# A change to a kernel

A Trainium2 kernel in raw Bass. Each change is traced through the code before it is run; then its result is given, and at the end why.

## The inputs

From the reference program:

~~~python
D_MODEL = 1024
BATCH = 1
SEQ = 2048
DEPTH = 1
DEC_BATCH = 8
DEC_SEQ = 4
PAST_LEN = 4096
PAGE_SIZE = 128
HEAD_DIM = 64
D_MIX = D_MODEL
C_RWKV = D_MIX // 2
C_ATT = D_MIX - C_RWKV
H_RWKV = C_RWKV // HEAD_DIM
H_ATT = C_ATT // HEAD_DIM
R_DECAY = 64
R_ICLR = 64
R_GATE = 128
GN_EPS = 64e-5
NORM_EPS = 1e-6
DILATED_CONFIGS = ((128, 1), (512, 4), (2048, 16))
WINDOW_MAX = max(w for w, _ in DILATED_CONFIGS)
N_GROUPS = 4
EXPERTS_PER_GROUP = 8
N_EXPERTS = N_GROUPS * EXPERTS_PER_GROUP
TOP_K_INNER = 2
D_EXPERT = 512
EXPERT_BLOCK = 128
NEG_INF = -1e30
kernel_name = 'hybrid_rwkv7_dilated_attn_hmoe_step'
~~~

The reference program's inputs, by name, type and shape:

~~~text
x_prompt: float32 [1, 2048, 1024]
x_sample: float32 [8, 4, 1024]
state_rwkv: float32 [1, 8, 8, 64, 64]
state_shift: float32 [1, 8, 1024]
cache_att_k: float32 [1, 8, 2048, 8, 64]
cache_att_v: float32 [1, 8, 2048, 8, 64]
norm_mix_g: float32 [1, 1024]
w_in: float32 [1, 1024, 3072]
rwkv_mu_rkv: float32 [1, 3, 512]
rwkv_mu_wag: float32 [1, 3, 1024]
rwkv_w0: float32 [1, 512]
rwkv_w1: float32 [1, 1024, 64]
rwkv_w2: float32 [1, 64, 512]
rwkv_a0: float32 [1, 512]
rwkv_a1: float32 [1, 1024, 64]
rwkv_a2: float32 [1, 64, 512]
rwkv_g1: float32 [1, 1024, 128]
rwkv_g2: float32 [1, 128, 512]
rwkv_k_k: float32 [1, 512]
rwkv_k_a: float32 [1, 512]
rwkv_r_k: float32 [1, 8, 64]
rwkv_ln_w: float32 [1, 512]
rwkv_ln_b: float32 [1, 512]
w_out: float32 [1, 1024, 1024]
norm_ffn_g: float32 [1, 1024]
router_group_w: float32 [1, 1024, 4]
router_group_b: float32 [1, 4]
router_expert_w: float32 [1, 1024, 32]
router_expert_b: float32 [1, 32]
expert_w1: float32 [1, 32, 1024, 512]
expert_w3: float32 [1, 32, 1024, 512]
expert_w2: float32 [1, 32, 512, 1024]
norm_final_g: float32 [1024]
~~~

## The kernel

This version passes the check below. Parts that the changes do not touch are left out, as marked.

~~~python
from contextlib import ExitStack
import math
import numpy as np
import concourse.bass as bass
from concourse import mybir
F32 = mybir.dt.float32
I32 = mybir.dt.int32
ALU = mybir.AluOpType
ACT = mybir.ActivationFunctionType
AX = mybir.AxisListType
P = 128
D = 1024
KT = D // P
H = 8
DH = 64
C = H * DH
# ... lines 17 to 19 left out
CH = 64
CW = 256
TT = CW // P
MR, MK, MV, KA, A0, K_K, R_K, LN_W, LN_B = range(9)
FT = 5 * P + 2
def projection(nc, x_p, x_s, shift_s, g_mix, w_in, mu_wag, w1, a1, g1, w2, a2, g2, w0, cols_in, consts,
# ... lines 26 to 31 left out
    NP = TP // TT
    JOBS = 20
    DECAY = math.exp(-0.5)
    with ExitStack() as ctx:
        sb = lambda n, s: ctx.enter_context(nc.sbuf_tensor(f"proj_{n}", s, F32))
        ps = lambda n: ctx.enter_context(nc.psum_tensor(f"proj_{n}", [P, 512], F32))
        sem = lambda n: ctx.enter_context(nc.semaphore(f"proj_{n}"))
        two = lambda n, s: [sb(f"{n}{j}", s) for j in range(2)]
        W = sb("w", [P, KT, 6 * C])
# ... lines 41 to 47 left out
        X, XN = two("x", [P, D]), sb("xn", [P, D])
        N4 = two("n4", [P, 4])
        XT = two("xt", [P, KT, CW + 1])
        DF, MX = two("diff", [P, CW]), two("mixed", [P, 3, CW])
        LTW, LTA, LTG = sb("ltw", [DH + 1, CW]), sb("lta", [P, CW]), sb("ltg", [P, CW])
        Z = sb("z", [P, TT, C])
        EV = two("ev", [P, CW])
        R, K, A, SQ, KH, RK, KK = (sb(n, [P, CW]) for n in ("r", "k", "a", "sq", "kh", "rk", "kk"))
        GG = two("gg", [P, CW])
# ... lines 57 to 59 left out
        GB = two("gb", [P, TT, 2, P])
        Q = two("q", [P, CW])
        O = sb("o", [P, C])
        x_ps, ag_ps, c_ps = ps("x_ps"), ps("ag_ps"), ps("c_ps")
        main_ps = [ps(f"main_ps{j}") for j in range(3)]
        lz_ps = [ps(f"lz_ps{j}") for j in range(2)]
# ... lines 66 to 87 left out
        blk = ctx.enter_context(nc.Block())
        width = lambda n: CW if n < NP else WS
        chunk_tiles = lambda n: range(TT * n, TT * n + TT) if n < NP else range(TP, TP + 1)
        halves = lambda n: 2 * TT if n < NP else 2
# ... lines 92 to 109 left out
        grown = lambda n: EX1[:, :, 1:CH + 1].rearrange("p (t c) k -> p t c k", c=2)
# ... lines 111 to 122 left out
        def _(sp):
# ... lines 124 to 155 left out
            sp.dma_start(gb[:], g_mix.rearrange("(a d) -> a d", a=1).broadcast_to([P, D])).then_inc(id_in, 16)
# ... lines 157 to 161 left out
            sp.dma_start(W[:, :, C:2 * C], weights[:, :, C:2 * C]).then_inc(w_in_sem[1], 16)
# ... lines 163 to 167 left out
            for j in (0, 2):
                sp.dma_start(W[:, :, j * C:(j + 1) * C], weights[:, :, j * C:(j + 1) * C]).then_inc(w_in_sem[j], 16)
            load_next(2)
            for j in (3, 4, 5):
                sp.dma_start(W[:, :, j * C:(j + 1) * C], weights[:, :, j * C:(j + 1) * C]).then_inc(w_in_sem[j], 16)
# ... lines 173 to 222 left out
        def _(pe):
# ... lines 224 to 246 left out
            def channels(n, kind, m):
# ... lines 248 to 251 left out
                for k in range(KT):
                    last = mm(out[:, 0:w + 1], W[:, k, kind * C + m * P:kind * C + (m + 1) * P], XT[n % 2][:, k, 0:w + 1], start=(k == 0), stop=(k == KT - 1))
                last.then_inc(filled, 1)
            def sample_turn(i, part, bank, at, m):
                return nc.tensor.transpose(bank[:, at + 1:at + 1 + WS], PAIRS[i][part, m * P:(m + 1) * P], ident[part, part])
# ... lines 257 to 288 left out
            def sample_pair(i):
                out = begin_job(pair_job(i))
                for k in range(KT):
                    for part, j in zip((upper, lower), ((1, 0), (2, 3), (4, 5))[i]):
                        last = mm(out[part, :], XT[NP % 2][:, k, 1:WS + 1], W[:, k, j * C:(j + 1) * C], start=(k == 0), stop=(k == KT - 1), skip_group_check=True)
                last.then_inc(filled, 1)
            def queries(n, i):
# ... lines 296 to 298 left out
                for k in range(KT):
                    last = mm(out[:, 0:CW], W[:, k, 3 * C + i * P:3 * C + (i + 1) * P], XT[n % 2][:, k, 1:CW + 1], start=(k == 0), stop=(k == KT - 1))
                last.then_inc(filled, 1)
            def rows(n, i):
# ... lines 303 to 306 left out
                for k in range(KT):
                    last = mm(out[:], XT[n % 2][:, k, 1 + i // 2 * P:1 + (i // 2 + 1) * P], W[:, k, j * C:(j + 1) * C], start=(k == 0), stop=(k == KT - 1))
# ... lines 309 to 345 left out
            for n in range(NP):
                pe.wait_ge(xt_copied, copies_before(n) + copies_of(n))
                pe.wait_ge(carried, n + 1)
                for m in range(4):
# ... lines 350 to 358 left out
                    if m < halves(n + 1):
# ... lines 360 to 384 left out
        def _(a):
# ... lines 386 to 396 left out
            def turn_copy(t, half):
# ... lines 398 to 403 left out
                if t < TP:
                    tt = t % TT
                    nc.scalar.copy(XT[n % 2][:, ks, 1 + tt * P:1 + (tt + 1) * P], x_ps[:].rearrange("p (k t) -> p k t", k=4)).then_inc(xt_copied, 1)
                else:
                    src = x_ps[:].rearrange("p (k t) -> p k t", k=4)
                    dst = XT[n % 2][:, ks, 1:WS + 1].rearrange("p k (b j) -> p k b j", j=SQ1)
                    nc.scalar.copy(dst[:, :, :, 1:SQ1], src[:, :, 0:TS].rearrange("p k (b j) -> p k b j", j=SJ)).then_inc(xt_copied, 1)
                    nc.scalar.copy(dst[:, :, :, 0], src[:, :, TS:TS + SB]).then_inc(xt_copied, 1)
            def low_act(n):
# ... lines 413 to 421 left out
                nc.scalar.copy(LTA[DH:P, 0:w], lz_ps[0][DH:P, 0:w]).then_inc(low_ready, 1)
# ... lines 423 to 439 left out
            def rates(n, m):
# ... lines 441 to 448 left out
                nc.scalar.copy(GG[u % 2][:, 0:w], ag_ps[:, CW:CW + w])
# ... lines 450 to 458 left out
            def exponents(n, m):
# ... lines 460 to 468 left out
                nc.scalar.copy(decay_of(n, m), EX1[:, :, CH].rearrange("p (t c) -> p t c", c=2)).then_inc(pc_copied, 1)
            def norm_roots(n, m):
# ... lines 471 to 474 left out
                nc.scalar.sqrt(KK[:, 0:width(n)], c_ps[:, 0:width(n)]).then_inc(root, 1)
            def sample_rate_acts():
# ... lines 477 to 484 left out
                nc.scalar.copy(GG[0][:, 0:SW], ag_ps[:, CW:CW + SW])
# ... lines 486 to 511 left out
            def sample_exponents():
# ... lines 513 to 517 left out
                nc.scalar.copy(sample_decay, EXS[:, 1:SW + 1].rearrange("p (b j) -> p b j", j=SQ1)[:, :, SQ1 - 1]).then_inc(pc_copied, 1)
            def sample_roots():
                a.wait_ge(kk_done, 4 * NP + 1)
                a.wait_ge(units, 4 * NP)
                nc.scalar.sqrt(KK[:, 0:SW], c_ps[:, SW:2 * SW]).then_inc(root, 1)
# ... lines 523 to 535 left out
            for n in range(NP):
                for m in range(4):
# ... lines 538 to 547 left out
                    if m < halves(n + 1):
# ... lines 549 to 568 left out
        def _(v):
# ... lines 570 to 620 left out
            def recurrence_rows(n, m):
# ... lines 622 to 624 left out
                v.tensor_tensor(unit_of(n, m, 1), tok(R), grown(n), ALU.mult)
                v.wait_ge(root, u + 1)
                v.tensor_scalar(KK[:, 0:w], KK[:, 0:w], 1e-12, None, ALU.max).then_inc(bound, 1)
                v.tensor_tensor(unit_of(n, m, 3), tok(KH), tok(EX2), ALU.mult)
                v.wait_ge(bound, u + 1)
                v.reciprocal(KK[:, 0:w], KK[:, 0:w]).then_inc(inverse, 1)
                v.wait_ge(inverse, u + 1)
                stt(KK[:, 0:w], K[:, 0:w], col(K_K, m), KK[:, 0:w], ALU.mult, ALU.mult).then_inc(unit, 1)
                v.wait_ge(unit, u + 1)
                stt(unit_of(n, m, 0), tok(KK), -1.0, grown_before(n), ALU.mult, ALU.mult).then_inc(a_done, 1)
                v.wait_ge(a_done, u + 1)
                v.tensor_tensor(KK[:, 0:w], KK[:, 0:w], A[:, 0:w], ALU.mult).then_inc(kka, 1)
                v.wait_ge(kka, u + 1)
                v.tensor_tensor(unit_of(n, m, 2), tok(KK), tok(EX2), ALU.mult).then_inc(units, 1)
# ... lines 639 to 682 left out
            def sample_recurrence_rows():
# ... lines 684 to 689 left out
                v.tensor_scalar(KK[:, 0:SW], KK[:, 0:SW], 1e-12, None, ALU.max).then_inc(bound, 1)
                v.wait_ge(bound, u + 1)
                v.reciprocal(KK[:, 0:SW], KK[:, 0:SW]).then_inc(inverse, 1)
                v.wait_ge(inverse, u + 1)
                for m in range(4):
                    last = stt(own(KK, m), own(K, m), col(K_K, m), own(KK, m), ALU.mult, ALU.mult)
                last.then_inc(unit, 1)
                v.wait_ge(unit, u + 1)
                stt(sample_unit(0), tok(KK), -1.0, tok(EXS), ALU.mult, ALU.mult).then_inc(a_done, 1)
                v.wait_ge(a_done, u + 1)
                v.tensor_tensor(KK[:, 0:SW], KK[:, 0:SW], A[:, 0:SW], ALU.mult).then_inc(kka, 1)
                v.wait_ge(kka, u + 1)
                v.tensor_tensor(sample_unit(2), tok(KK), tok(EX2), ALU.mult).then_inc(units, 1)
# ... lines 703 to 762 left out
SHORT = 2
# ... lines 764 to 777 left out
def rwkv_chunks(nc, ft_p, sample_feat, sample_decay, y_p, y_s, cons, first_F, cons_ld, feat_ld, state_p_out, state_in, state_s_out, zero_rows, zeros_stored,
                next_X, next_QT, next_ident, next_mask, k_in, qt, ident_in, mask_in, next_x_ld, next_q_ld, next_c_in):
    U32 = mybir.dt.uint32
    NP = ft_p.shape[0]
# ... lines 782 to 784 left out
    NL = LEVELS - 1
    ZB = zero_rows.shape[0] // P
    levels_of = lambda i: NL if i < NP else SHORT - 1
    base = lambda i: NL * min(i, NP) + (SHORT - 1) * max(0, i - NP)
    with ExitStack() as ctx:
        sb = lambda n, s: ctx.enter_context(nc.sbuf_tensor(f"rwkv_{n}", s, F32))
        ps = lambda n: ctx.enter_context(nc.psum_tensor(f"rwkv_{n}", [P, 512], F32))
        sem = lambda n: ctx.enter_context(nc.semaphore(f"rwkv_{n}"))
        ring = lambda n, s, k: [sb(f"{n}{j}", s) for j in range(k)]
        two = lambda n: [sem(f"{n}{j}") for j in range(2)]
        ident = cons[:, 0:P]
        eyes, b_mask, k_mask = (cons[:, (1 + j) * P:(2 + j) * P] for j in range(3))
        level = lambda l: cons[:, (4 + l) * P:(5 + l) * P]
        U = ring("u", [P, 5, H, DH], 3)
        F = first_F + [sb(f"feat{j}", [P, 4, FT]) for j in range(1, 4)]
# ... lines 800 to 806 stand in the diff
        S = ring("s", [P, 4, DH], 2)
# ... lines 808 to 814 stand in the diff
        c_in = cons_ld
        f_ld = feat_ld + [sem(f"features_loaded{j}") for j in range(1, 4)]
        turned, u_copied, zero_set = sem("turned"), sem("rows_copied"), sem("zero_set")
# ... lines 818 to 824 stand in the diff
        y_begun, y_done, y_copied = sem("y_begun"), sem("y_done"), sem("y_copied")
        y_st = two("y_stored")
        s_turned, s_copied, s_st = sem("state_turned"), sem("state_copied"), sem("state_stored")
# ... lines 828 to 833 stand in the diff
        feature = lambda n, e, q, j, c: F[n % 4][part(e), q, j * P + c * CH:j * P + (c + 1) * CH]
        blk = ctx.enter_context(nc.Block())
        @blk.sync
        def _(sp):
            def load(n):
                sp.dma_start(F[n % 4][:], ft_p[n]).then_inc(f_ld[n % 4], 16)
            def load_state(m):
                for c in range(2):
                    sp.dma_start(NAT[m % 2][part(c), :].rearrange("v (h k) -> v h k", h=H), state_in[2 * m + c].rearrange("h v k -> v h k")).then_inc(nat_ld[m % 2], 16)
            def store_state(m):
                sp.wait_ge(so_copied, m + 1)
                for c in range(2):
                    sp.dma_start(state_s_out[2 * m + c].rearrange("h v k -> v h k"), SN[m % 2][part(c), :].rearrange("v (h k) -> v h k", h=H)).then_inc(sn_st[m % 2], 16)
# ... lines 847 to 850 left out
            for n in range(NT):
                sp.wait_ge(y_copied, n + 1)
# ... lines 853 to 879 left out
        def _(g):
# ... lines 881 to 889 left out
            for n in range(NT):
                if n >= NP:
                    spread(n)
                if n >= 3:
                    for j in range(2):
                        g.wait_ge(hg_done[j], n - 2)
                nc.gpsimd.tensor_copy(T[n % 3][:], wide(eyes, H)).then_inc(t_init, 1)
                if n == 0:
                    nc.gpsimd.memset(zero[:], 0.0).then_inc(zero_set, 1)
                    g.wait_ge(zero_set, 1)
                for j in range(ZB * n // NT, ZB * (n + 1) // NT):
                    g.dma_start(zero_rows[j * P:(j + 1) * P, :], zero[:]).then_inc(zeros_stored, 16)
            g.wait_ge(zeros_stored, 16 * ZB)
        @blk.tensor
# ... lines 904 to 932 stand in the diff
                        pe.wait_ge(f_ld[n % 4], 16 * (n // 4 + 1))
                    else:
                        pe.wait_ge(f_spread, n - NP + 1)
                    if n >= 1:
                        pe.wait_ge(c_copied, n)
                        pe.wait_ge(t0, 3 * n)
                    if n > NP:
                        pe.wait_ge(si_copied, n - NP)
                else:
                    pe.wait_ge(u_copied, 4 * n + 2)
                for b in range(2):
                    j = (0, 2, 3, 4)[2 * half + b]
                    for q in range(4):
                        last = nc.tensor.transpose(head_ps[b][:, q * P:(q + 1) * P], F[n % 4][:, q, j * P:(j + 1) * P], ident)
                    last.then_inc(turned, 1)
            def products(n, j):
                for q in range(4):
                    for e in range(2):
                        for c in range(2):
                            last = mm(head_ps[e][part(c), q * P:(q + 1) * P], feature(n, e, q, j, c), F[n % 4][part(e), q, 0:2 * P].rearrange("p (j t) -> p j t", j=2)[:, :, part(c)],
                                      start=True, stop=True, skip_group_check=True)
                return last
            def b_products(n):
                pe.wait_ge(u_copied, 4 * n + 4)
                products(n, 2).then_inc(b_done, 1)
            def k_products(n):
                pe.wait_ge(b_masked, 2 * n + 2)
                products(n, 3).then_inc(k_done, 1)
            def n_products(n):
                pe.wait_ge(k_masked, 2 * n + 2)
                for q in range(4):
                    for e in range(2):
                        for c in range(2):
                            last = mm(head_ps[e][part(c), q * DH:(q + 1) * DH], feature(n, e, q, 0, c), feature(n, e, q, 2, c),
                                      start=True, stop=True, skip_group_check=True)
                last.then_inc(n_done, 1)
            def values(n):
# ... lines 970 to 988 stand in the diff
                u, x = U[n % 3], HG[n % 2]
                for g in range(2):
                    pe.wait_ge(hg_copied[g], n + 1)
                for q in range(4):
                    for e in range(2):
                        for c in range(2):
                            h = 2 * q + e
                            mm(tail_ps[c][part(e), q * P:q * P + DH], x[part(c), h, 0:DH], NB[n % 3][part(c), h, DH:P], start=True, stop=True, skip_group_check=True)
                    for e in range(2):
                        for c in range(2):
                            h = 2 * q + e
                            mm(tail_ps[c][part(e), q * P + DH:(q + 1) * P], x[part(c), h, 0:DH], u[part(c), 1, h, :], start=True, stop=True, skip_group_check=True)
# ... lines 1001 to 1005 left out
                for q in range(4):
                    for e in range(2):
                        for c in range(2):
                            h = 2 * q + e
                            mm(state_ps[c][part(e), q * DH:(q + 1) * DH], u[part(c), 1, h, :], x[part(c), h, DH:P], start=(q == 0), stop=False, skip_group_check=True)
                for q in range(4):
                    for e in range(2):
                        for c in range(2):
                            h = 2 * q + e
                            last = mm(state_ps[c][part(e), q * DH:(q + 1) * DH], u[part(c), 2, h, :], u[part(c), 3, h, :], start=False, stop=False, skip_group_check=True)
                last.then_inc(qm_done, 1)
            def y_inside(n):
                u, x = U[n % 3], HG[n % 2]
                pe.wait_ge(qm_ready, n + 1)
                for q in range(4):
                    for e in range(2):
                        for c in range(2):
                            h = 2 * q + e
                            mm(tail_ps[e][part(c), q * DH:(q + 1) * DH], NB[n % 3][part(c), h, DH:P], x[part(c), h, DH:P], start=(q == 0), stop=False, skip_group_check=True)
                for q in range(4):
                    for e in range(2):
                        for c in range(2):
                            h = 2 * q + e
                            last = mm(tail_ps[e][part(c), q * DH:(q + 1) * DH], KK[n % 3][part(c), h, DH:P], u[part(c), 3, h, :], start=False, stop=False, skip_group_check=True)
                last.then_inc(y_begun, 1)
            def entering(n, c, e, q):
                return S[c][part(e), q, :] if n < NP else SI[n % 2][part(e), q, c, :]
            def given(m):
                n = NP + m
                pe.wait_ge(nat_ld[m % 2], 32 * (m // 2 + 1))
                pe.wait_ge(t0, 3 * n + 2)
                for q in range(4):
                    last = nc.tensor.transpose(head_ps[1][:, q * P:(q + 1) * P], NAT[m % 2][:, q * P:(q + 1) * P], ident)
                last.then_inc(si_turned, 1)
            def final(m):
                n = NP + m
                pe.wait_ge(s_ready[1], n + 1)
                for q in range(4):
                    last = mm(state_ps[0][:, q * P:(q + 1) * P], SO[m % 2][:, q].rearrange("p c v -> p (c v)"), ident, start=True, stop=True, skip_group_check=True)
                last.then_inc(so_turned, 1)
            def step(n, c):
# ... lines 1047 to 1055 left out
                for q in range(4):
                    for e in range(2):
                        h = 2 * q + e
                        last_y = mm(tail_ps[e][part(c), q * DH:(q + 1) * DH], QM[c][part(e), q, 0:DH], entering(n, c, e, q), start=False, stop=(q == 3), skip_group_check=True)
                for q in range(4):
                    for e in range(2):
                        last = mm(state_ps[c][part(e), q * DH:(q + 1) * DH], QM[c][part(e), q, DH:P], entering(n, c, e, q), start=False, stop=(q == 3), skip_group_check=True)
# ... lines 1063 to 1066 left out
            for i in range(-1, NT + 1):
                levels, head, tail = 0 <= i < NT, i + 1 < NT, i >= 1
                longer = 0 <= i < NP
                if levels:
                    w(i, 1)
                if head:
# ... lines 1073 to 1077 left out
                if tail:
                    hg(i - 1)
                if longer:
                    w(i, 2)
                if head:
                    turn(i + 1, 1)
                if longer:
                    grow(i, 2)
                if tail:
                    parts(i - 1)
                if longer:
                    w(i, 3)
                if head:
                    b_products(i + 1)
                if longer:
                    grow(i, 3)
                if tail:
                    y_inside(i - 1)
                if longer:
                    w(i, 4)
                if head:
                    k_products(i + 1)
                if longer:
# ... lines 1101 to 1116 stand in the diff
            for q in range(4):
                last = mm(head_ps[0][0:DH, q * P:(q + 1) * P], S[0][:, q, :], ident, start=True, stop=True, skip_group_check=True)
            last.then_inc(s_turned, 1)
# ... lines 1120 to 1135 stand in the diff
                    nc.scalar.copy(HG[n % 2][:, 4 * g:4 * g + 4, :].rearrange("p h k -> p (h k)"), tail_ps[g][:]).then_inc(hg_copied[g], 1)
            def y_copy(n):
                a.wait_ge(y_done, n + 1)
                if n >= 2:
                    a.wait_ge(y_st[n % 2], 16 * (n // 2))
                y = Y[n % 2][:].rearrange("p (q e k) -> p e q k", q=4, e=2)
                for e in range(2):
                    last = nc.scalar.copy(y[:, e], four(tail_ps[e][:, 0:256]))
                last.then_inc(y_copied, 1)
            def c_copy(n):
                a.wait_ge(c_done, n + 1)
                nc.scalar.copy(U[n % 3][:, 4].rearrange("p h k -> p (h k)"), head_ps[0][:]).then_inc(c_copied, 1)
            def given_copy(m):
                a.wait_ge(si_turned, m + 1)
                nc.scalar.copy(SI[(NP + m) % 2][:].rearrange("p q c v -> p (q c v)"), head_ps[1][:]).then_inc(si_copied, 1)
            def final_copy(m):
# ... lines 1152 to 1154 left out
                nc.scalar.copy(SN[m % 2][:], state_ps[0][:]).then_inc(so_copied, 1)
            for i in range(-1, NT + 1):
                levels, head, tail = 0 <= i < NT, i + 1 < NT, i >= 1
                longer = 0 <= i < NP
                if levels:
                    w_copy(i, 1)
                if i - 2 >= NP:
                    final_copy(i - 2 - NP)
                if head:
                    rows(i + 1, 0)
                if tail:
                    hg_copy(i - 1)
                if longer:
                    w_copy(i, 2)
                if head:
                    rows(i + 1, 1)
                if longer:
# ... lines 1172 to 1181 stand in the diff
            a.wait_ge(s_turned, 1)
# ... lines 1183 to 1192 stand in the diff
            def begin(n):
                v.wait_ge(n_done, n + 1)
# ... lines 1195 to 1201 stand in the diff
                    v.wait_ge(s_done[1], n)
                for c in range(2):
                    x = four(tail_ps[c][:])
                    v.tensor_tensor(QM[c][:, :, 0:DH], x[:, :, 0:DH], F[n % 4][:, :, P + c * CH:P + (c + 1) * CH], ALU.add)
                    last = v.tensor_tensor(QM[c][:, :, DH:P], x[:, :, DH:P], wide(eyes[:, 0:DH], 4), ALU.add)
                last.then_inc(qm_ready, 1)
            def state(n, c):
                v.wait_ge(s_done[c], n + 1)
                if n >= NP + 2:
                    v.wait_ge(so_turned, n - NP - 1)
                after = S[1 - c][:] if n < NP else SO[n % 2][:, :, c, :]
                v.tensor_tensor(after, four(state_ps[c][:, 0:256]), F[n % 4][:, :, 5 * P + c:5 * P + c + 1].broadcast_to([P, 4, DH]), ALU.mult).then_inc(s_ready[c], 1)
            v.memset(S[0][:], 0.0).then_inc(s_clear, 1)
            v.wait_ge(c_in, 16)
            for i in range(-1, NT + 1):
# ... lines 1217 to 1252 stand in the diff
T = 4
NQ = 3 * T * H
NT = 9
def attention(nc, X, QT, ident, mask, spare, x_ld, q_ld, c_in, k_in, v_in, qkv_s, cache_k, cache_v, masks_s, o_out, m_out, os_out, ms_out):
    S = k_in.shape[0]
    TP = S // P
    QP = S // 4
    blocks = [(c, d, r, b) for c, d in ((0, 1), (1, 4), (2, 16)) for r in range(d) for b in range(TP // d)]
    NBK = len(blocks)
    NU = 2 * NBK
    NV, NX, NO, NSC = 5, len(X), 3, 3
    B, N = cache_k.shape[0], cache_k.shape[1]
    at_new, first_at, period = 7, 13, 8
    at = lambda b: first_at + period * b
    with ExitStack() as ctx:
        sb = lambda n, s: ctx.enter_context(nc.sbuf_tensor(f"att_{n}", s, F32))
        ps = lambda n: ctx.enter_context(nc.psum_tensor(f"att_{n}", [P, 512], F32))
        sem = lambda n: ctx.enter_context(nc.semaphore(f"att_{n}"))
        ring = lambda n, s, k: [sb(f"{n}{j}", s) for j in range(k)]
        KT = sb("kt", [P, 4, S])
        V = ring("v", [P, H, VW], NV)
        SC = ring("sc", [P, 4, 2 * P], NSC)
        PT = ring("pt", [P, 4, 2, P], 2)
        NM = sb("nm", [P, NBK, H])
        O = ring("o", [P, H, VW], NO)
        s_ps = [[ps(f"s_ps{k}_{e}") for e in range(2)] for k in range(2)]
        t_ps = [ps(f"t_ps{j}") for j in range(2)]
        o_ps = [ps(f"o_ps{j}") for j in range(2)]
# ... lines 1281 to 1291 left out
        SQ = ring("s_q", [P, T, C], 2)
# ... lines 1293 to 1297 left out
        SX, PR, ML = sb("s_sx", [NQ, P + T]), sb("s_p", [NQ, P + T]), ring("s_ml", [NQ, 2], 2)
        PB, PN = sb("s_pb", [P, NQ]), sb("s_pn", [T, NQ])
        OM, OS = sb("s_om", [NQ, C]), ring("s_o", [NQ, VW], 2)
# ... lines 1301 to 1307 left out
        blk = ctx.enter_context(nc.Block())
        first = lambda u: blocks[u // 2][3] == 0
        k_from = lambda u: P if first(u) else 0
        four = lambda x: x.rearrange("p (q k) -> p q k", q=4)
        @blk.sync
        def _(sp):
# ... lines 1314 to 1329 left out
            def load_sample_q(b):
                rows = qkv_s[b * T:(b + 1) * T, 0:C]
                sp.dma_start(SQ[b % 2][:], rows.rearrange("(o t) k -> o t k", o=1).broadcast_to([P, T, C])).then_inc(sq_ld[b % 2], 16)
# ... lines 1333 to 1356 left out
            for n in range(NBK):
# ... lines 1358 to 1361 left out
                if n == 0:
                    for b in range(B):
                        rows = qkv_s[b * T:(b + 1) * T, 0:C]
                        sp.dma_start(PRD[0][b * T:(b + 1) * T], rows.rearrange("(o t) k -> o t k", o=1).broadcast_to([T, T, C])).then_inc(sn_ld, 16)
# ... lines 1366 to 1385 left out
        def _(g):
# ... lines 1387 to 1389 left out
            wide = lambda x, p: x.rearrange("p (o k) -> p o k", o=1).broadcast_to([p, T, C])
            def product(b, g):
# ... lines 1392 to 1401 left out
                keys = wide(SK[:, 0, :], P) if g == 0 else SK[:, key_group(g), :]
                nc.gpsimd.tensor_tensor(PRD[i % 2], keys, SQ[b % 2][:], ALU.mult).then_inc(s_prod, 1)
            def by_tile(b):
# ... lines 1405 to 1409 left out
                nc.gpsimd.tensor_tensor(LM[:], PB[:].rearrange("p (o q) -> p o q", o=1).broadcast_to([P, NT, NQ]), tile_of, ALU.mult).then_inc(s_lm, 1)
# ... lines 1411 to 1413 left out
            nc.gpsimd.tensor_tensor(PRD[1][0:B * T], wide(KNA, B * T), PRD[0][0:B * T], ALU.mult).then_inc(s_new, 1)
# ... lines 1415 to 1529 left out
        def _(a):
            def k_copy(t):
                a.wait_ge(x_turned, t + 1)
                nc.scalar.copy(KT[:, :, t * P:(t + 1) * P], four(t_ps[1][:])).then_inc(k_copied, 1)
            def exps(u):
                n, half = u // 2, u % 2
                k0 = k_from(u)
                for hl in range(4):
                    a.wait_ge(masked, 4 * u + hl + 1)
                    nc.scalar.activation(SC[u % NSC][:, hl, k0:], SC[u % NSC][:, hl, k0:], ACT.Exp, bias=NM[:, n, 4 * half + hl:4 * half + hl + 1], scale=-1.0).then_inc(exped, 1)
            def p_copy(u):
# ... lines 1541 to 1543 left out
                k0 = k_from(u)
                nc.scalar.copy(PT[u % 2][:, 0:2].rearrange("p a k q -> p a (k q)")[:, :, k0:], t_ps[0][:].rearrange("p (a k) -> p a k", a=2)[:, :, k0:]).then_inc(p_low, 1)
            def o_copy(u):
# ... lines 1547 to 1550 left out
                nc.scalar.copy(O[n % NO][:, 4 * half:4 * half + 4, :].rearrange("p h k -> p (h k)"), o_ps[u % 2][:, 0:4 * VW]).then_inc(o_copied, 1)
            def load_sample_q(b):
# ... lines 1553 to 1555 left out
                a.dma_start(SQ[b % 2][:], rows.rearrange("(o t) k -> o t k", o=1).broadcast_to([P, T, C])).then_inc(sq_ld[b % 2], 16)
# ... lines 1557 to 1610 left out
        def _(v):
            def mask_min(u):
                n, half = u // 2, u % 2
                k0 = k_from(u)
# ... lines 1615 to 1617 left out
                for hl in range(4):
                    pl, e = hl // 2, hl % 2
                    v.tensor_tensor_reduce(SC[u % NSC][:, hl, k0:], s_ps[u % 2][e][:, pl * 2 * P + k0:(pl + 1) * 2 * P], mask[:, k0:], 1.0, 3e38,
                                           ALU.add, ALU.min, NM[:, n, 4 * half + hl:4 * half + hl + 1]).then_inc(masked, 1)
            def p_copy(u):
# ... lines 1623 to 1625 left out
                k0 = k_from(u)
                v.tensor_copy(PT[u % 2][:, 2:4].rearrange("p a k q -> p a (k q)")[:, :, k0:], t_ps[1][:].rearrange("p (a k) -> p a k", a=2)[:, :, k0:]).then_inc(p_high, 1)
# ... lines 1628 to 1633 left out
            def mask_new():
                v.wait_ge(s_in, 16)
                v.wait_ge(s_new_sum, 1)
                v.scalar_tensor_tensor(SNM[:].rearrange("p (c q) -> p c q", c=3), SN[:].rearrange("p (o q) -> p o q", o=1).broadcast_to([B * T, 3, T * H]),
# ... lines 1638 to 1701 left out
def sample_masks():
# ... lines 1703 to 1709 left out
    sel = np.broadcast_to((np.arange(NT)[:, None] == tile[None]).reshape(1, -1), (P, NT * NQ))
# ... lines 1711 to 1714 left out
E = 32
FAR = 1e30
def router_consts():
    i = np.arange(P)
    row = lambda n: np.broadcast_to((np.arange(n) - n).astype(np.float32), (P, n))
    return np.ascontiguousarray(np.concatenate([np.eye(P), i[:, None] < i[None, :], np.ones((P, P)), row(G), row(E)], 1).astype(np.float32))
def output_projection(nc, groups, w_out, g_ffn, router_w, router_b, consts, HH, hn_out, OH, RG, SLOT, BT, next_consts, next_consts_in, next_c_in):
# ... lines 1722 to 1725 left out
    NB = 3
    with ExitStack() as ctx:
        sb = lambda n, s, d=F32: ctx.enter_context(nc.sbuf_tensor(f"out_{n}", s, d))
        ps = lambda n: ctx.enter_context(nc.psum_tensor(f"out_{n}", [P, 512], F32))
        sem = lambda n: ctx.enter_context(nc.semaphore(f"out_{n}"))
        W = sb("w", [P, KT, D])
# ... lines 1732 to 1737 left out
        ring = lambda n, s, k: [sb(f"{n}{j}", s) for j in range(k)]
        Y, GT = ring("y", [P, C], NB), ring("gt", [P, 4, 2, P], NB)
        O3, M3 = ring("o3", [P, 3, H, VW], NB), ring("m3", [P, 3, H], NB)
        HN = ring("hn", [P, D], NB)
        CAT, CT = ring("cat", [P, D], 2), ring("ct", [P, KT, P], 2)
        HT = sb("ht", [P, KT, P])
        YSQ, XSQ = ring("ysq", [P, C], 2), sb("xsq", [P, D])
        S8, E3, L3, N1 = ring("s8", [P, 6, H], 2), ring("e3", [P, 3, H], 2), ring("l3", [P, 3, H], 2), ring("n1", [P, 4], 2)
        M8 = ring("m8", [P, 4, H], 2)
# ... lines 1747 to 1752 left out
        cat_ps = [ps(f"cat_ps{j}") for j in range(2)]
        proj_ps = [ps(f"proj_ps{j}") for j in range(2)]
        hn_ps = [ps(f"hn_ps{j}") for j in range(2)]
        lg_ps = ps("lg_ps")
# ... lines 1757 to 1785 left out
        for i, (t0, t1) in enumerate(batches):
# ... lines 1787 to 1790 left out
            for t in range(t0 + 1, t1 + 1):
# ... lines 1792 to 1797 left out
        over = lambda x, n, k: x.rearrange("p (h o) -> p h o", o=1).broadcast_to([x.shape[0], n, k])
# ... lines 1799 to 1801 left out
        blk = ctx.enter_context(nc.Block())
        @blk.sync
        def _(sp):
            row = lambda x, n: x.rearrange("(a d) -> a d", a=1).broadcast_to([P, n])
# ... lines 1806 to 1869 left out
        def _(v):
            def unit_rows(t):
# ... lines 1872 to 1882 left out
                v.tensor_tensor(E3[s][:], M8[s][:, 1:2, :].broadcast_to([P, 3, H]), M3[j][:], ALU.subtract).then_inc(och, 1)
            def merge_weights(t):
# ... lines 1885 to 1896 left out
                v.tensor_tensor(E3[s][:], E3[s][:], M8[s][:, 3:4, :].broadcast_to([P, 3, H]), ALU.mult).then_inc(och, 1)
# ... lines 1898 to 1947 left out
            def route_pick(i, piece):
                t0, t1 = batches[i]
                n = t1 - t0
                lg, le = LGG[:, t0:t1, :], LGE[:, t0:t1, :]
                g4, e32, oh1, oh2 = (lambda k: G4[:, k, t0:t1, :]), (lambda k: E32[:, k, t0:t1, :]), OH[:, t0:t1, 0, :], OH[:, t0:t1, 1, :]
                r1 = lambda k: R1[:, k, t0:t1]
                each = lambda x, m: x.rearrange("p (t o) -> p t o", o=1).broadcast_to([P, n, m])
                all_g = iota_g.rearrange("p (o k) -> p o k", o=1).broadcast_to([P, n, G])
                all_e = iota_e.rearrange("p (o k) -> p o k", o=1).broadcast_to([P, n, E])
# ... lines 1957 to 2012 left out
                if piece == 3:
                    if i == 0:
# ... lines 2015 to 2019 left out
                        v.tensor_tensor(RG[:, t0:t1, 0], r1(3), r1(9), ALU.mult).then_inc(rch, 1)
                        ready("gate2")
                        v.tensor_tensor(RG[:, t0:t1, 1], RG[:, t0:t1, 0], r1(7), ALU.mult).then_inc(rch, 1)
# ... lines 2023 to 2030 left out
                    v.tensor_tensor(BOTH[:, t0:t1, :], oh1, oh2, ALU.add).then_inc(rch, 1)
                    for t in range(t0 + 1, t1 + 1):
                        ready(f"before{t}")
                        v.tensor_tensor(PX[:, t, :], PX[:, t - 1, :], BOTH[:, t - 1, :], ALU.add).then_inc(rch, 1)
            def last_differences():
                t0, t1 = batches[1]
                each = lambda x, m: x.rearrange("p (t o) -> p t o", o=1).broadcast_to([P, t1 - t0, m])
                v.tensor_tensor(G4[:, 1, t0:t1, :], LGG[:, t0:t1, :], each(R1[:, 0, t0:t1], G), ALU.subtract)
                v.tensor_tensor(R1[:, 6, t0:t1], R1[:, 5, t0:t1], R1[:, 4, t0:t1], ALU.subtract).then_inc(gate_less, 1)
            def last_sums():
                t0, t1 = batches[1]
                v.wait_ge(gate_exps, 1)
                v.tensor_scalar(R1[:, 8, t0:t1], R1[:, 7, t0:t1], 1.0, None, ALU.add)
                v.tensor_reduce(R1[:, 2, t0:t1], G4[:, 0, t0:t1, :], AX.X, ALU.add).then_inc(gate_chain, 1)
                v.wait_ge(gate_chain, 1)
                v.tensor_tensor(R1[:, 9, t0:t1], R1[:, 2, t0:t1], R1[:, 8, t0:t1], ALU.mult).then_inc(gate_chain, 1)
            def last_gates():
                t0, t1 = batches[1]
                v.wait_ge(gate_chain, 2)
                v.reciprocal(RG[:, t0:t1, 0], R1[:, 9, t0:t1]).then_inc(gate_chain, 1)
                v.wait_ge(gate_chain, 3)
                v.tensor_tensor(RG[:, t0:t1, 1], RG[:, t0:t1, 0], R1[:, 7, t0:t1], ALU.mult).then_inc(gate_chain, 1)
# ... lines 2053 to 2086 left out
            CNT, PRE, BASE, BLOCKS = E32[:, 0, 0, :], E32[:, 0, 1:3, :], E32[:, 0, 3, :], E32[:, 0, 4, :]
# ... lines 2088 to 2110 left out
            base = lambda t: BASE.rearrange("p (o e) -> p o e", o=1).broadcast_to([P, t, E])
            v.tensor_tensor(E32[:, 1, 0:TP, :], hn_ps[1][:].rearrange("p (t e) -> p t e", e=E), base(TP), ALU.add)
# ... lines 2113 to 2119 left out
        def _(a):
# ... lines 2121 to 2128 left out
            def cat_copy(t):
# ... lines 2130 to 2133 left out
                nc.scalar.copy(CT[s][:, 4:8, :].rearrange("p k t -> p (k t)"), cat_ps[1][:]).then_inc(cat_copied, 1)
# ... lines 2135 to 2147 left out
            def hn_copy(t):
# ... lines 2149 to 2151 left out
                for j in range(2):
                    last = nc.scalar.copy(HT[:, 4 * j:4 * j + 4, :].rearrange("p k t -> p (k t)"), hn_ps[j][:])
# ... lines 2154 to 2163 left out
            for j in range(2):
                cols = slice(512 * j, 512 * (j + 1))
                nc.scalar.dma_start(W[:, :, cols], w_out.rearrange("(k p) n -> p k n", p=P)[:, :, cols]).then_inc(w_in[j], 16)
# ... lines 2167 to 2197 left out
        def _(pe):
# ... lines 2199 to 2252 left out
            wide = lambda x: x.rearrange("p t e -> p (t e)")
# ... lines 2254 to 2273 left out
def dispatch(nc, cn, c_in, SLOT, IDX, w1, w3, W1, W3, loaded):
# ... lines 2275 to 2277 left out
    with ExitStack() as ctx:
        sb = lambda n, s, d=F32: ctx.enter_context(nc.sbuf_tensor(f"disp_{n}", s, d))
        sem = lambda n: ctx.enter_context(nc.semaphore(f"disp_{n}"))
# ... lines 2281 to 2283 left out
        bf, slot, place = sb("block", [P, NA]), sb("slot", [P, NA]), sb("place", [P, NA])
# ... lines 2285 to 2326 left out
def experts(nc, hn, IDX, y_rows, w1, w3, w2, ident_in, BT, first_w1, first_w3, w13_first):
    HF = FE // 2
    with ExitStack() as ctx:
        sb = lambda n, s: ctx.enter_context(nc.sbuf_tensor(f"moe_{n}", s, F32))
        sem = lambda n: ctx.enter_context(nc.semaphore(f"moe_{n}"))
# ... lines 2332 to 2337 left out
        ps = lambda n: ctx.enter_context(nc.psum_tensor(f"moe_{n}", [P, 512], F32))
        p1, p3, px, ph, py = ps("gate"), ps("up"), ps("xt_ps"), ps("ht_ps"), ps("y_ps")
# ... lines 2340 to 2345 left out
        y_ev, y_st = sem("y_copied"), sem("y_stored")
# ... lines 2347 to 2448 left out
        def _(a):
            def xt(b):
# ... lines 2451 to 2453 left out
                nc.scalar.copy(XT[:].rearrange("p k t -> p (k t)"), px[:]).then_inc(xt_ready, 1)
            def ht_before(b):
                a.wait_ge(h_turned, b)
                nc.scalar.copy(HT[:].rearrange("p k t -> p (k t)"), ph[:, 0:2 * P]).then_inc(ht_ready, 1)
# ... lines 2458 to 2508 left out
def combine(nc, groups, HH, y_rows, g_final, RG, SLOT):
# ... lines 2510 to 2512 left out
    NB = 6
    with ExitStack() as ctx:
        sb = lambda n, s: ctx.enter_context(nc.sbuf_tensor(f"comb_{n}", s, F32))
        sem = lambda n: ctx.enter_context(nc.semaphore(f"comb_{n}"))
# ... lines 2517 to 2527 left out
        def _(sp):
            sp.dma_start(gf[:], g_final.rearrange("(a d) -> a d", a=1).broadcast_to([P, D])).then_inc(g_in, 16)
# ... lines 2530 to 2601 left out
def hybrid_layer(nc, a, consts, outs):
    S = a["x_prompt"].shape[0]
# ... lines 2604 to 2607 left out
    NB = moe_blocks(N)
# ... lines 2609 to 2620 left out
    zeros_stored = lasting.enter_context(nc.semaphore("zeros_stored"))
    early = ExitStack()
    ahead = lambda n, shape: early.enter_context(nc.sbuf_tensor(f"ahead_{n}", shape, F32))
    signal = lambda n: early.enter_context(nc.semaphore(f"ahead_{n}"))
# ... lines 2625 to 2640 left out
    with ExitStack() as ctx:
# ... lines 2642 to 2646 left out
        disp_consts, disp_c_in = kept("dispatch_consts", [P, consts["dispatch"].shape[1]]), ctx.enter_context(nc.semaphore("dispatch_consts_loaded"))
# ... lines 2648 to 2652 left out
        first_w1, first_w3, w13_first = kept("first_gate", [P, KT, FE]), kept("first_up", [P, KT, FE]), ctx.enter_context(nc.semaphore("first_gate_up_loaded"))
# ... lines 2654 to 2665 left out
    S = a["x_prompt"].shape[0]
# ... lines 2667 to 2685 left out
~~~

## The check

Each version is built for the chip and then run in the instruction-level simulator with its race detector on. The run must end, and the outputs must be finite and agree with the reference within bounds. A version can fail by a data race, a semaphore race, a deadlock, NaN or inf, wrong values, a read of memory that it has not written, or a refusal by the build. The simulator fills memory that was never written with NaN and refuses most reads of bytes that still belong to an earlier tile.

## Change 1, to the kernel above

~~~diff
--- before.py
+++ after.py
@@ -800,7 +800,7 @@
         NB = ring("nt_br", [P, H, P], 3)
         KK = ring("ka_kr", [P, H, P], 3)
         T = ring("t", [P, H, P], 3)
-        W = ring("w", [P, 4, DH], 2)
+        W = sb("w", [P, H, DH])
         HG = ring("hg", [P, H, P], 2)
         QM = ring("qm", [P, 4, P], 2)
         zero = sb("zero", [P, D])
@@ -808,7 +808,8 @@
         Y = ring("y", [P, C], 2)
         SV = sb("sv", [DH, C])
         NAT, SI, SO, SN = ring("nat", [P, C], 2), ring("si", [P, 4, 2, DH], 2), ring("so", [P, 4, 2, DH], 2), ring("sn", [P, C], 2)
-        head_ps, level_ps, tail_ps, state_ps = ([ps(f"{n}_ps{j}") for j in range(2)] for n in ("head", "level", "tail", "state"))
+        head_ps, tail_ps, state_ps = ([ps(f"{n}_ps{j}") for j in range(2)] for n in ("head", "tail", "state"))
+        level_ps = ctx.enter_context(nc.psum_tensor("rwkv_level_ps", [P, 2, H, DH], F32))
         f_cleared, f_spread = sem("sample_tiles_cleared"), sem("sample_tiles_spread")
         given_feat = sample_feat.rearrange("p j (m b k) -> p m j b k", m=4, b=SB)
         given_decay = sample_decay.rearrange("p (m b) -> p m b", m=4)
@@ -818,7 +819,7 @@
         b_done, b_masked, k_done, k_masked = sem("b_products"), sem("b_masked"), sem("k_products"), sem("k_masked")
         n_done, t_init, t0 = sem("n_products"), sem("inverse_cleared"), sem("inverse_begun")
         c_done, c_copied = sem("values_done"), sem("values_copied")
-        w_done, w_copied, g_done, t_set = two("w_done"), two("w_copied"), two("grown"), two("inverse_set")
+        w_done, w_copied, g_done, t_set = sem("w_done"), sem("w_copied"), sem("grown"), sem("inverse_set")
         hg_done, hg_copied = two("hg_done"), two("hg_copied")
         qm_done, qm_ready = sem("parts_done"), sem("parts_ready")
         s_clear, s_done, s_ready = sem("state_cleared"), two("step_done"), two("state_ready")
@@ -828,6 +829,7 @@
         nat_ld, sn_st = two("given_loaded"), two("final_stored")
         si_turned, si_copied, so_turned, so_copied = sem("given_turned"), sem("given_copied"), sem("final_turned"), sem("final_copied")
         part = lambda c: slice(c * DH, (c + 1) * DH)
+        other = lambda c: part(1 - c)
         by_parity = lambda x: x.rearrange("p (q e) k -> p e q k", e=2)
         four = lambda x: x.rearrange("p (q k) -> p q k", q=4)
         wide = lambda x, n: x.rearrange("p (o k) -> p o k", o=1).broadcast_to([P, n, x.shape[1]])
@@ -904,29 +906,25 @@
         def _(pe):
             mm = nc.tensor.matmul
             def w(i, l):
-                for g in range(2):
-                    pe.wait_ge(t0, 3 * i + 3)
-                    if base(i) + l > 1:
-                        pe.wait_ge(t_set[g], base(i) + l - 1)
-                    for hh in range(4):
-                        h = 4 * g + hh
-                        for c in range(2):
-                            last = mm(level_ps[g][part(c), hh * DH:(hh + 1) * DH], NB[i % 3][part(c), h, 0:DH], T[i % 3][part(c), h, 0:DH],
-                                      start=True, stop=True, skip_group_check=True)
-                    last.then_inc(w_done[g], 1)
+                pe.wait_ge(t0, 3 * i + 3)
+                if base(i) + l > 1:
+                    pe.wait_ge(t_set, base(i) + l - 1)
+                for h in range(H):
+                    for c in range(2):
+                        last = mm(level_ps[other(c), 0, h, :], NB[i % 3][part(c), h, 0:DH], T[i % 3][part(c), h, 0:DH],
+                                  start=True, stop=True, skip_group_check=True)
+                last.then_inc(w_done, 1)
             def grow(i, l):
-                for g in range(2):
-                    pe.wait_ge(w_copied[g], base(i) + l)
-                    for hh in range(4):
-                        h = 4 * g + hh
-                        for c in range(2):
-                            if l < levels_of(i):
-                                mm(level_ps[g][part(c), hh * P:hh * P + DH], T[i % 3][part(c), h, DH:P], W[g][part(c), hh, :],
-                                   start=True, stop=True, skip_group_check=True)
-                        for c in range(2):
-                            last = mm(level_ps[g][part(c), hh * P + DH:(hh + 1) * P], W[g][part(c), hh, :], T[i % 3][part(c), h, DH:P],
-                                      start=True, stop=True, skip_group_check=True)
-                    last.then_inc(g_done[g], 1)
+                pe.wait_ge(w_copied, base(i) + l)
+                for h in range(H):
+                    for c in range(2):
+                        if l < levels_of(i):
+                            mm(level_ps[part(c), 0, h, :], T[i % 3][other(c), h, DH:P], W[other(c), h, :],
+                               start=True, stop=True, skip_group_check=True)
+                    for c in range(2):
+                        last = mm(level_ps[other(c), 1, h, :], W[other(c), h, :], T[i % 3][other(c), h, DH:P],
+                                  start=True, stop=True, skip_group_check=True)
+                last.then_inc(g_done, 1)
             def turn(n, half):
                 if half == 0:
                     if n < NP:
@@ -970,19 +968,19 @@
                 pe.wait_ge(t0, 3 * n + 1)
                 for h in range(H):
                     for c in range(2):
-                        last = mm(head_ps[0][part(c), h * DH:(h + 1) * DH], KK[n % 3][part(c), h, 0:DH], U[n % 3][part(c), 3, h, :],
+                        last = mm(head_ps[0][other(c), h * DH:(h + 1) * DH], KK[n % 3][part(c), h, 0:DH], U[n % 3][part(c), 3, h, :],
                                   start=True, stop=True, skip_group_check=True)
                 last.then_inc(c_done, 1)
             def hg(n):
+                pe.wait_ge(t_set, base(n + 1))
+                pe.wait_ge(c_copied, n + 1)
+                if n >= 1:
+                    pe.wait_ge(y_copied, n)
                 for g in range(2):
-                    pe.wait_ge(t_set[g], base(n + 1))
-                    pe.wait_ge(c_copied, n + 1)
-                    if n >= 1:
-                        pe.wait_ge(y_copied, n)
                     for hh in range(4):
                         h = 4 * g + hh
                         for c in range(2):
-                            last = mm(tail_ps[g][part(c), hh * P:(hh + 1) * P], T[n % 3][part(c), h, DH:P], U[n % 3][part(c), 0:5:4, h, :],
+                            last = mm(tail_ps[g][part(c), hh * P:(hh + 1) * P], T[n % 3][other(c), h, DH:P], U[n % 3][other(c), 0:5:4, h, :],
                                       start=True, stop=True, skip_group_check=True)
                     last.then_inc(hg_done[g], 1)
             def parts(n):
@@ -1101,16 +1099,16 @@
                     grow(i, 4)
                 if tail:
                     step(i - 1, 0)
+                if head:
+                    n_products(i + 1)
                 if longer:
                     w(i, 5)
                 if head:
-                    n_products(i + 1)
+                    values(i + 1)
                 if longer:
                     grow(i, 5)
                 if tail:
                     step(i - 1, 1)
-                if head:
-                    values(i + 1)
                 if head and i + 1 >= NP:
                     given(i + 1 - NP)
             final(NT - 1 - NP)
@@ -1120,16 +1118,20 @@
         @blk.scalar
         def _(a):
             def w_copy(i, l):
-                for g in range(2):
-                    a.wait_ge(w_done[g], base(i) + l)
-                    nc.scalar.copy(W[g][:].rearrange("p h k -> p (h k)"), level_ps[g][:, 0:4 * DH]).then_inc(w_copied[g], 1)
+                a.wait_ge(w_done, base(i) + l)
+                nc.scalar.copy(W[:], level_ps[:, 0]).then_inc(w_copied, 1)
             def rows(n, half):
                 if n >= 3:
                     a.wait_ge(y_done, n - 2)
                 for b in range(2):
                     j = 2 * half + b
                     a.wait_ge(turned, 4 * n + j + 1)
-                    nc.scalar.copy(U[n % 3][:, j].rearrange("p h k -> p (h k)"), head_ps[b][:]).then_inc(u_copied, 1)
+                    if j == 0:
+                        for c in range(2):
+                            last = nc.scalar.copy(U[n % 3][other(c), j].rearrange("p h k -> p (h k)"), head_ps[b][part(c), :])
+                    else:
+                        last = nc.scalar.copy(U[n % 3][:, j].rearrange("p h k -> p (h k)"), head_ps[b][:])
+                    last.then_inc(u_copied, 1)
             def hg_copy(n):
                 for g in range(2):
                     a.wait_ge(hg_done[g], n + 1)
@@ -1172,10 +1174,10 @@
                     w_copy(i, 3)
                     w_copy(i, 4)
                     w_copy(i, 5)
+                if head:
+                    c_copy(i + 1)
                 if tail:
                     y_copy(i - 1)
-                if head:
-                    c_copy(i + 1)
                 if head and i + 1 >= NP:
                     given_copy(i + 1 - NP)
             final_copy(NT - 1 - NP)
@@ -1183,10 +1185,12 @@
             nc.scalar.copy(SV[:], head_ps[0][0:DH, :]).then_inc(s_copied, 1)
         @blk.vector
         def _(v):
-            def put(i, l, g):
-                v.wait_ge(g_done[g], base(i) + l)
-                k0 = 0 if l < levels_of(i) else DH
-                v.copy_predicated(T[i % 3][:, 4 * g:4 * g + 4, k0:P], wide(level(l)[:, k0:P], 4).bitcast(U32), four(level_ps[g][:])[:, :, k0:P]).then_inc(t_set[g], 1)
+            def put(i, l):
+                v.wait_ge(g_done, base(i) + l)
+                x0 = 0 if l < levels_of(i) else 1
+                halves = T[i % 3][:].rearrange("p h (x k) -> p x h k", x=2)[:, x0:2]
+                block = level(l).rearrange("p (x o k) -> p x o k", x=2, o=1)[:, x0:2].broadcast_to([P, 2 - x0, H, DH])
+                v.copy_predicated(halves, block.bitcast(U32), level_ps[:, x0:2]).then_inc(t_set, 1)
             def masked(n, e, dst, done, mask, out):
                 v.wait_ge(done, n + 1)
                 v.tensor_tensor(by_parity(dst[n % 3][:])[:, e], four(head_ps[e][:]), wide(mask, 4), ALU.mult).then_inc(out, 1)
@@ -1195,7 +1199,10 @@
                 v.wait_ge(t_init, n + 1)
                 for e in range(2):
                     v.copy_predicated(by_parity(T[n % 3][:])[:, e, :, 0:DH], wide(level(0)[:, 0:DH], 4).bitcast(U32), four(head_ps[e][:, 0:256])).then_inc(t0, 1)
-                v.copy_predicated(T[n % 3][:, :, DH:P], wide(level(0)[:, DH:P], H).bitcast(U32), NB[n % 3][:, :, 0:DH]).then_inc(t0, 1)
+                for c in range(2):
+                    block = level(0)[part(c), DH:P].rearrange("p (o k) -> p o k", o=1).broadcast_to([DH, H, DH])
+                    last = v.copy_predicated(T[n % 3][other(c), :, DH:P], block.bitcast(U32), NB[n % 3][part(c), :, 0:DH])
+                last.then_inc(t0, 1)
             def parts(n):
                 v.wait_ge(qm_done, n + 1)
                 if n >= 1:
@@ -1217,36 +1224,27 @@
                 levels, head, tail = 0 <= i < NT, i + 1 < NT, i >= 1
                 longer = 0 <= i < NP
                 if levels:
-                    put(i, 1, 0)
-                    put(i, 1, 1)
+                    put(i, 1)
                 if longer:
-                    put(i, 2, 0)
-                    put(i, 2, 1)
+                    put(i, 2)
                 if tail:
                     parts(i - 1)
                 if head:
                     masked(i + 1, 0, NB, b_done, b_mask, b_masked)
-                if longer:
-                    put(i, 3, 0)
-                if head:
                     masked(i + 1, 1, NB, b_done, b_mask, b_masked)
                 if longer:
-                    put(i, 3, 1)
+                    put(i, 3)
                 if head:
                     masked(i + 1, 0, KK, k_done, k_mask, k_masked)
-                if longer:
-                    put(i, 4, 0)
-                if head:
                     masked(i + 1, 1, KK, k_done, k_mask, k_masked)
                 if longer:
-                    put(i, 4, 1)
+                    put(i, 4)
                 if tail:
                     state(i - 1, 0)
                 if head:
                     begin(i + 1)
                 if longer:
-                    put(i, 5, 0)
-                    put(i, 5, 1)
+                    put(i, 5)
                 if tail:
                     state(i - 1, 1)
 VW = DH + 1
~~~

### Trace

1. Hunks in order.
 - `W`: two `[P, 4, DH]` tiles become one `[P, H, DH]`.
 - `level_ps`: two tensors become one `[P, 2, H, DH]`.
 - `w_done, w_copied, g_done, t_set`: pairs become single semaphores. `other(c)` is new.
 - `w`, `grow`: one pass over H, operands and outputs on swapped partition halves.
 - `values`, `hg`: `head_ps[0][other(c)]` out, `T` and `U` read at `other(c)`; `hg` waits once.
 - PE order: `n_products` before `w(i, 5)`, `values` before `grow(i, 5)`.
 - `w_copy`, `rows`: one W copy; `U` index 0 copied crosswise.
 - ACT order: `c_copy` before `y_copy`.
 - `put`, `begin`: one predicated copy over both halves; crosswise second half of T.
 - Vector order: `put` calls merged, masked pairs adjacent.

2. Space. `W` holds 8*64*4 = 2048 bytes per partition, as the two old tiles of 1024 did. `level_ps` is 2*8*64*4 = 4096 bytes, two 2 KiB banks. With head, tail and state at two banks each the total is 8, which is all the banks. The six other tensors are a bank each, so `level_ps[:, 0]` is one whole bank and `level_ps[:, 1]` the next. A matmul output is 64 fp32 inside one bank.

3. Do the swapped halves stay consistent? Let c = 0. `w` multiplies `NB[part(0)]` with `T[part(0), h, 0:DH]` and writes partitions 64..127 of bank 0. `w_copy` copies straight, so `W[64..127]` is chunk 0. `grow` multiplies `T[other(0), h, DH:P]` with `W[other(0)]`, both at 64..127, and writes bank 0 at `part(0)`, where T's first half of chunk 0 lives. The second product has the same rows and writes bank 1 at `other(0)`, where T's second half of chunk 0 lives. `put` pairs x = 0 with columns 0:DH and x = 1 with DH:P, partitions straight. Chunk 1 mirrors this.

4. Is T's second half placed that way at the start? `begin` writes `T[other(c), :, DH:P]` from `NB[part(c), :, 0:DH]`. The init copies `wide(eyes, H)` over all of T. `QM` adds `eyes[:, 0:DH]` to both partition halves, which fits a block identity repeated in each half. The masks `level(l)[:, DH:P]` now meet chunk c on the other half. Their construction is left out; each was applied alike to every head of two separate 64-row chunks, so a mask that depends on the local row only is unaffected by the swap. Nothing printed contradicts that.

5. Do the consumers follow? `hg` reads `T[other(c), h, DH:P]` and `U[other(c), 0:5:4]`. Index 0: `rows` sends `head_ps[b][part(c)]` to `U[other(c), j]` for j = 0. Index 4: `values` writes `head_ps[0][other(c)]` and `c_copy` copies straight. Both are swapped, and the output goes to `tail_ps[g][part(c)]`, unswapped. The printed later readers use u indices 1, 2, 3 only, all copied straight. The x operand from `HG` stays natural.

6. Semaphore counts. i = 0, l = 1: base 0, `w` skips `t_set`; `w_copy` waits 1, `grow` waits `w_copied` 1, `put` waits `g_done` 1 and makes `t_set` 1. l = 2 waits `t_set` 1. With the printed five levels, tile 1 begins by waiting 5, and `hg(0)` waits `base(1)` = 5. A sample tile has one level: base rises by 1, `x0` = 1, only bank 1 is grown and `put` reads only bank 1. Each semaphore has one incrementing engine, so no other increment can meet a wait.

7. Can the single W or a bank be overwritten early? `w(l)` waits `t_set` l-1, made by `put(l-1)` after `g_done`; so W's readers and both banks' readers have ended. `grow` waits `w_copied` before it overwrites bank 0. Bank 1 was last read by the put that `w` waited for. Closed by those two waits.

8. Row tiles. The Trainium skill's PSUM page says two TensorE writes at the same time from different row tiles of one tiling mode to one bank and quadrant collide. Bank 0: `w` maps row half 0 to output half 1 and row half 1 to output half 0. `grow`'s first product maps `other(c)` to `part(c)`, the same mapping. Bank 1 always maps a half to itself. `head_ps[0]`: `n_products` maps straight, `values` maps across, with `pe.wait_ge(t0, 3 * n + 1)` between, which follows `n_done` and the read of `head_ps[0]`. `tail_ps`: `hg` maps across; before it stands `y_copied`, after it `hg_copied`. No pair remains unordered.

9. Deadlock in a middle trip. PE: grow4, step(i-1,0), n_products, w5, values, grow5, step(i-1,1). Vector: KK masks, put4, state 0, begin, put5, state 1. `n_products` needs the KK masks, which need `k_products`, before grow4 on PE. `w5` needs put4, which needs grow4. `values` needs begin, which needs `s_done[0]` and `n_done`, both already issued. `grow5` needs `w_copy(i, 5)`, which needs w5. ACT then runs `c_copy` after values and `y_copy` after step 1. The masked NB pair needs `b_products`, before grow3, so it comes before put3 without a cycle. At the first trip only the head calls run; at the last neither `head` nor `levels` holds. `step`'s own waits are left out, but step keeps its place after step 0's state.

10. Does early `c_copy` lose a guard on `U[n % 3]` index 4? For n = i+1 the slot's former tile is i-2. `rows(n, ...)` on the same queue waited `y_done` n-2 = i-1, so tile i-2's `hg` reads are finished. `hg` still waits `y_copied` n itself before overwriting `tail_ps`.

11. Single increments on the last of two instructions. `rows` j = 0 increments on the second ACT copy; the skill describes ScalarE's queue as strict FIFO, and `y_copy` signals the same shape. `begin` does so on VectorE, as `parts` does for four writes. Both write disjoint halves.

12. Operand legality. `copy_predicated` takes three free dims: destination steps 64, 128, 1; mask 64, 0, 1; source two whole banks. The skill's advanced page allows one instruction to read several PSUM banks. `begin` has both SBUF inputs at `part(c)`, so the back end's equal-start comparison for CopyPredicated holds; only the output starts elsewhere. That explains slicing the mask at `part(c)`. ACT reads 64 partitions at 0 and writes at 64, aligned quadrants. Off-diagonal 64x64 matmul tiles match the tile position to operand starts, as `parts` does with `x[part(c)]` into `part(e)`.

13. Weighing. No fault was followed to a failure. The riskiest new access is `values` writing `head_ps[0]` across halves, closed by the wait on `t0`; next is the two-bank predicated read, closed by `g_done`. The residual doubt lies in the unseen masks and in the builder's view of the three-dimensional `copy_predicated`. The forecast is that it passes.

Verdict before the run: it passes the check (chance of passing: 86 in 100).

### Result

The version passed the check. It also gave the right result on a Trainium2 chip.

## Why change 1 passed

A near version failed with a data race:

~~~text
RaceCondition: Single-core race (core 0)
WRITE(rwkv_si0) without proper synchronization with prior op READ(rwkv_si0) which is PE instruction #9536, but this WRITE is only synchronized with PE instructions through #9527.
Prior Instruction I-14642 :  PE Matmult out=[dt.float32@rwkv_state_ps1_set:[[512, 64], [1, 64]]] in=[dt.float32@rwkv_si0_set+64:[[512, 64], [1, 64]], dt.float32@rwkv_qm1_set+64:[[512, 64], [1, 64]]] start_tensor_calc=False stop_tensor_calc=False tile_size=(64, 64) tile_position=(0, 0) 
[cut]
~~~

From that version to this one:

~~~diff
--- before.py
+++ after.py
@@ -1106,10 +1106,10 @@
                 if head:
                     values(i + 1)
-                if head and i + 1 >= NP:
-                    given(i + 1 - NP)
                 if longer:
                     grow(i, 5)
                 if tail:
                     step(i - 1, 1)
+                if head and i + 1 >= NP:
+                    given(i + 1 - NP)
             final(NT - 1 - NP)
             for q in range(4):
@@ -1177,8 +1177,8 @@
                 if head:
                     c_copy(i + 1)
+                if tail:
+                    y_copy(i - 1)
                 if head and i + 1 >= NP:
                     given_copy(i + 1 - NP)
-                if tail:
-                    y_copy(i - 1)
             final_copy(NT - 1 - NP)
             a.wait_ge(s_turned, 1)
~~~

The change reorders the end of each trip on PE and ACT. The easily broken place is the two-slot `SI` ring. `given_copy(m)` writes `SI[(NP + m) % 2]` at i + 1 = NP + m. In that trip `step(i - 1, 1)` works on tile NP + m - 2 and, once that is a sample tile, reads the same slot through `entering`. The guard is that `given(i + 1 - NP)` still stands after `step(i - 1, 1)` on PE. Its `last.then_inc(si_turned, 1)` comes after those reads, and the Trainium skill's TensorE page says matmuls complete in program order. `a.wait_ge(si_turned, m + 1)` therefore orders the copy behind them.

The near version issued `given` before `grow(i, 5)` and `step(i - 1, 1)`, and ran `given_copy` before `y_copy`. The message fits: the unordered PE read of `rwkv_si0` is a matmul of `rwkv_qm1` into `rwkv_state_ps1`, the state product of step 1, and the write is synchronized only through an earlier PE instruction. The writer is likely `given_copy`; the printed message does not name it. The rule is the checker's, stated in the message.

The swapped halves hold because T's second half, `U` indices 0 and 4, and W all move to `other(c)`, while `hg` returns its result to `part(c)`.

The trace in hindsight. The forecast was right. Steps 3, 5, 7 and 9 carry it: consistent halves, reuse behind `t_set` and `w_copied`, no cycle.

No step tested the `SI` slot. Step 9 follows the new order but leaves out `given` and `given_copy`, the very place where the near version raced, so that risk was not closed.

Step 8 is false in "`n_products` maps straight": for `head_ps[0]` it reads rows `part(0)` for both outputs `part(c)`. The wait on `t0` still separates it from `values`.

Step 4 rested on left-out masks and step 9 left `step`'s waits open; the simulator and chip results settle both, and also step 13's doubt about the three-dimensional `copy_predicated`.

To carry over. When blocks on PE and ACT are reordered, list every two-slot buffer whose reuse is guarded only by a transpose's position after the old slot's last matmul read, and check that its increment still follows that read.
